# A change to a kernel

A Trainium2 kernel in raw Bass. Each change is traced through the code before it is run; then its result is given, and at the end why.

## The inputs

From the reference program:

~~~python
D_MODEL = 1024
BATCH = 1
SEQ = 512
DEPTH = 1
EPS = 1e-6
POOL_WINDOWS = (2, 4, 8, 16)
POOL_GROUPS = 4
POOL_WIDTH = D_MODEL // 2
POOL_GROUP_DIM = POOL_WIDTH // POOL_GROUPS
DN_HEADS = 8
DN_HEAD_DIM = 128
DN_WIDTH = DN_HEADS * DN_HEAD_DIM
CONV_WIDTH = 4
CHUNK = 64
PEER_HEADS = 8
N_KEYS = 128
N_EXPERTS = N_KEYS * N_KEYS
PEER_TOPK = 16
PEER_HALF = 128
PEER_QUERY_DIM = 2 * PEER_HALF
PEER_BLOCK = 64
SPLIT_POINTS = (
    POOL_WIDTH,
    POOL_WIDTH + 3 * DN_WIDTH,
    POOL_WIDTH + 4 * DN_WIDTH,
    POOL_WIDTH + 4 * DN_WIDTH + DN_HEADS,
    POOL_WIDTH + 4 * DN_WIDTH + 2 * DN_HEADS,
    POOL_WIDTH + 4 * DN_WIDTH + 2 * DN_HEADS + D_MODEL,
)
IN_COLS = POOL_WIDTH + 4 * DN_WIDTH + 2 * DN_HEADS + 2 * D_MODEL
HEAD_DIM = 64
NSA_HEADS = 8
NSA_KV_HEADS = 2
SWA_HEADS = 8
SWA_KV_HEADS = 2
CMP_BLOCK = 32
CMP_STRIDE = 16
CMP_HIDDEN = 256
SLC_BLOCK = 64
N_SELECT = 16
NSA_WINDOW = 512
SWA_WINDOW = 128
Q_BLOCK = 128
RMS_EPS = 1e-6
NEG = -1e30
def setup_inputs(seed=0):
    out = dict(first_inputs(seed))
    for name, value in second_inputs(seed + 1).items():
        if name != "x":
            out[name + "_2"] = value
    return out
def setup_inputs(seed=0):
    import zlib
    import numpy as np
    out = dict(_drawn_inputs(seed))
    spreads = {}
    factors = {'b_ada_2': 4.03, 'g_post_2': 2.67, 'pe_cmp_k_2': 64.0, 'pe_cmp_v_2': 8.0}
    for name, (base, spread) in spreads.items():
        noise = np.random.default_rng([zlib.crc32(name.encode()), seed]).standard_normal(out[name].shape)
        drawn = base * np.exp(spread * noise) if base else spread * noise
        out[name] = __import__('jax').numpy.asarray(drawn.astype(out[name].dtype))
    for name, factor in factors.items():
        out[name] = (out[name] * factor).astype(out[name].dtype)
    return out
~~~

## The kernel

This version passes the check below. Parts that the changes do not touch are left out, as marked.

~~~python
import numpy as np
import concourse.bass as bass
from concourse import mybir
from contextlib import ExitStack
D = 1024
S = 512
P = 128
KT = D // P
TT = S // P
HEADS = 8
HD = 128
TOPK = 16
RING = 8
EPS = 1e-6
EXPERTS_A = 128
GROUP = 4
BLOCK_T = 64
# ... lines 18 to 36 left out
STREAM = {}
# ... lines 38 to 41 left out
    STREAM[_n] = _at
    _at += _w
N_STREAM = _at
class Steps:
    def __init__(self, sem, names):
        self.sem, self.names = sem, names
    def done(self, rnd, name):
        return rnd * len(self.names) + self.names.index(name) + 1
def program(nc, x_in, stream, params_in, consts_in, keys_in, out):
# ... lines 51 to 56 stand in the diff
            return ctx.enter_context(nc.sbuf_tensor(name, [P, cols], dt))
        def sem(name):
            return ctx.enter_context(nc.semaphore(name))
# ... lines 60 to 62 left out
        acts = sb("acts", 2 * KT * S)
        ring_at = -(-nc.sbuf_base // 32) * 32
        ring = sb("ring", RING * 1024)[:, :].rearrange("p (s n) -> p s n", s=RING)
        RS = sb("rstd", S)
        small = sb("small", 1024)
        work_at = -(-nc.sbuf_base // 32) * 32
        work = sb("work", 31600)
        ps = ctx.enter_context(nc.psum_tensor("ps", [P, 8, 512], f32))
        def const(name):
            a, w = CONST[name]
            return consts[:, a:a + w]
        def param(name):
# ... lines 75 to 80 stand in the diff
            v = base[:, at:at + n]
            if len(dims) == 1:
                return v
            names = "abcd"[:len(dims)]
            return v.rearrange(f"p ({' '.join(names)}) -> p {' '.join(names)}", **dict(zip(names, dims)))
        def over(ap, axis, n):
            v = ap.unsqueeze(axis)
            shape = list(v.shape)
            shape[axis] = n
            return v.broadcast_to(shape)
        XT = view(acts, 0, KT, S)
        XN = view(acts, KT * S, KT, S)
        class Region:
            def __init__(self, base, at=0):
                self.base, self.at = base, at
            def take(self, *dims):
                v = view(self.base, self.at, *dims)
                self.at += int(np.prod(dims))
                return v
        sm = Region(small)
        w32 = sm.take(KT)
        ea, beta, a_in, sp_a, sp_b = sm.take(8), sm.take(TT, 8), sm.take(TT, 8), sm.take(TT, 8), sm.take(TT, 8)
        g_log, gc, egc, nbeg = sm.take(TT, 8), sm.take(TT, 8), sm.take(TT, 8), sm.take(TT, 8)
        mod, g_eff = sm.take(24), sm.take(KT)
# ... lines 105 to 107 left out
        zero_exp, zero_v, zero_w, rtok, RS16 = sm.take(8), sm.take(8), sm.take(8), sm.take(TT), sm.take(16)
# ... lines 109 to 126 left out
        r2 = Region(work)
        QP, keys = r2.take(16, S), r2.take(16, P)
        SC, SC2, CAND, CAND2 = r2.take(2, TT, P), r2.take(TT, P), r2.take(TT, 128), r2.take(TT, 128)
        BITS = r2.take(4, 512)
        CAND_FLAT = CAND.rearrange("p c n -> p (c n)")
        V1, I1, I1F = r2.take(TT, 16, TOPK), r2.take(TT, 16, TOPK), r2.take(TT, 16, TOPK)
        TOP, POS, PF = r2.take(TT, 8, TOPK), r2.take(TT, 8, TOPK), r2.take(2, TT, 8, TOPK)
# ... lines 134 to 159 stand in the diff
        r5 = Region(work)
        QA, ZZ, GT2, KD = r5.take(8, S), r5.take(8, S), r5.take(16, S), r5.take(3, 2, S)
        at2 = r5.at
        SQ1 = view(work, 0, KT, S)
        Z_HI, Z_LO = split_at("delta_hi", work_at, 0, KT, S), split_at("delta_lo", work_at, 24 * S, KT, S)
# ... lines 165 to 174 left out
        w_loaded = [sem(f"w_loaded_{s}") for s in range(RING)]
        tile_done = sem("tile_done")
        bank_free = [sem(f"bank_free_{b}") for b in range(4)]
# ... lines 178 to 203 left out
        sc_done, sc_ready, topk_done, cand_ready = (sem(n) for n in (
# ... lines 205 to 207 left out
        turned, turned_read = sem("turned"), sem("turned_read")
        onehot_a, onehot_b, gated_a = sem("onehot_a"), sem("onehot_b"), sem("gated_a")
        ada_rows, ada_turned = sem("ada_rows"), sem("ada_turned")
        token_mm, gate_out = sem("token_mm"), sem("gate_out")
# ... lines 212 to 218 stand in the diff
        dup_done, xc_ready, cb_ready = sem("dup_done"), sem("xc_ready"), sem("cb_ready")
        v_ready, hid_ready, kv_done, kc_ready = sem("v_ready"), sem("hid_ready"), sem("kv_done"), sem("kc_ready")
# ... lines 221 to 235 left out
        def key_cols(kind, i):
            if kind == "cmp":
                return NC_CMP, 0
# ... lines 239 to 247 stand in the diff
            return v.rearrange("p (a s n) -> p a s n", s=2, n=2 ** level)[:, :, side, :]
        IN_TILES, DN_TILES, IN2_TILES, OUT_TILES = 52, 16, 41, 16
        SPLIT_BEFORE = {STREAM["w_in"]: 0, STREAM["dn_up"]: IN_TILES, STREAM["w_in_2"]: IN_TILES + DN_TILES,
                        STREAM["o_nsa"]: IN_TILES + DN_TILES + IN2_TILES}
# ... lines 252 to 254 left out
        @block.sync
        def _(sp):
# ... lines 257 to 269 stand in the diff
        def _(pool):
            g_ = nc.gpsimd
            count = [0]
            def link(ins):
                count[0] += 1
                ins.then_inc(g_chain, 1)
                pool.wait_ge(g_chain, count[0])
# ... lines 277 to 279 left out
            for g in range(4):
                pool.wait_ge(bank_free[g], 1)
                src = XA[:, g, :]
                for x in range(g + 1):
                    dst = pool_tmp[:, x % 2, :]
# ... lines 285 to 293 left out
            for r in range(HEADS // 2):
# ... lines 295 to 314 left out
                for l in range(1, LEVELS):
                    def lk(p, h, s):
# ... lines 317 to 322 left out
                        g_.tensor_tensor(s.lk, s.df, over(m, 1, TT), ALU.mult).then_inc(dG[p].sem, 1)
# ... lines 324 to 326 left out
            for d in range(KT):
                pool.wait_ge(bank_free[d % 4], (60 + d) // 4 + 1)
                g_.tensor_tensor(XN[:, d, :], GT[:, d, :], GT[:, 8 + d, :], ALU.add).then_inc(merged, 1)
            for h in range(8):
# ... lines 331 to 336 left out
                g_.tensor_tensor(CAND[:, :, 64:112].rearrange("p c (a b) -> p c a b", a=12),
                                 over(a[:, :, 4:16], 3, 4), over(b[:, :, 0:4], 2, 12), ALU.add).then_inc(cand_ready, 1)
            with pool.Fori(0, S // 16) as j:
                for u in range(0, 16, 4):
                    pool.wait_ge(onehot_a, j * 4 + (u // 4 + 1))
                    rows = ONE_A[:, u:u + 4, :]
# ... lines 343 to 355 stand in the diff
                pool.wait_ge(w_done, i * 8 + 8)
                load(i * 2 + 3, 1)
            for m in range(124, 129):
                pool.wait_ge(bank_free[m % 4], m // 4 + 1)
# ... lines 360 to 374 left out
            for d in range(KT):
                pool.wait_ge(bank_free[(137 + d) % 4], (137 + d) // 4 + 1)
                g_.tensor_tensor(XN[:, d, :], GT2[:, d, :], GT2[:, 8 + d, :], ALU.add).then_inc(merged, 1)
            pool.wait_ge(dup_done, 64)
        @block.scalar
        def _(act):
            def link(ins):
                a_count[0] += 1
                ins.then_inc(a_chain, 1)
                act.wait_ge(a_chain, a_count[0])
            a_count = [0]
            def take(m, dst, func):
                return nc.scalar.activation(dst, ps[:, m % 4, :], func)
# ... lines 388 to 530 left out
            for t in range(DN_TILES):
                act.wait_ge(tile_done, nd + t + 1)
# ... lines 533 to 537 left out
                else:
                    d = t - KT
                    act.wait_ge(bank_free[d % 4], (68 + d) // 4 + 1)
# ... lines 541 to 543 left out
            for hz in range(17):
                if hz < 16:
                    act.wait_ge(tile_done, STREAM["query"] + hz + 1)
                    take(76 + hz, QP[:, hz, :], ACT.Copy).then_inc(bank_free[hz % 4], 1)
                if hz:
                    q = hz - 1
                    act.wait_ge(sc_done, q + 1)
                    if q >= 2:
# ... lines 552 to 638 stand in the diff
                act.wait_ge(final_part, k + 1)
                square(k, XT, XN)
            root(3)
            n0 = STREAM["w_in_2"]
# ... lines 643 to 647 left out
            for u in range(16):
                act.wait_ge(tile_done, n0 + u + 1)
                tile_high(n0, u + 2, W_HI2)
                take(92 + u, QA[:, u, :] if u < 8 else ZZ[:, u - 8, :], ACT.Copy if u < 8 else ACT.Silu)\
                    .then_inc(bank_free[u % 4], 1)
            with act.Fori(0, 2) as i:
                for u in range(8):
                    act.wait_ge(tile_done, i * 8 + (n0 + 17 + u))
                    tile_high(n0, 18 + u, W_HI2, i)
                    take(108 + u, GT2[:, ds(i * 8 + u, 1), :].rearrange("p o t -> p (o t)"), ACT.Sigmoid)\
                        .then_inc(bank_free[u % 4], 1)
            for u in range(5):
                act.wait_ge(tile_done, n0 + 33 + u)
# ... lines 661 to 677 left out
            def exps(u):
                kind, h = UNITS[u]
                par = u % 3
# ... lines 681 to 689 left out
            def copies(u):
                kind, h = UNITS[u]
                par = u % 2
# ... lines 693 to 734 left out
        def _(dve):
            v = nc.vector
            count = [0]
            def link(ins):
                count[0] += 1
                ins.then_inc(v_chain, 1)
                dve.wait_ge(v_chain, count[0])
# ... lines 742 to 946 left out
            for q in range(16):
                dve.wait_ge(sc_ready, q + 1)
                top16([SC[:, q % 2, c, :] for c in range(TT)], [SC2[:, c, :] for c in range(TT)],
                      [V1[:, c, q, :] for c in range(TT)], [i1u[:, c, q, :] for c in range(TT)], topk_done)
                if q % 2 == 0 and q:
                    pick(q // 2 - 1)
# ... lines 953 to 958 stand in the diff
            bits = [BITS[:, x, :].bitcast(u32) for x in range(4)]
            for dst, op, n in zip(bits, (ALU.logical_shift_right,) * 2 + (ALU.bitwise_and,) * 2, (4, 2, 12, 3)):
                last = v.tensor_scalar(dst, flat, n, None, op)
            link(last)
# ... lines 963 to 970 left out
            for z in range(2):
                rank = PF[:, z, :, :, :].rearrange("p c h k -> p (c h) k")
                idx = I1F.rearrange("p c (h z) j -> p (c h) z j", z=2)[:, :, z, :]
                for j in range(TOPK):
                    v.scalar_tensor_tensor(PICK[z][:, j, :].rearrange("p (n k) -> p n k", k=TOPK), rank, float(j),
                                           over(idx[:, :, j], 2, TOPK), ALU.is_equal, ALU.mult).then_inc(picked, 1)
            dve.wait_ge(ge_ready, 1)
# ... lines 978 to 1052 stand in the diff
            for k in range(KT):
                v.tensor_scalar(XN[:, k, :], XN[:, k, :], mod[:, k:k + 1], None, ALU.add).then_inc(norm_part, 1)
            n0 = STREAM["w_in_2"]
            for t in range(2):
                tile_low(n0, t, W_HI2)
# ... lines 1058 to 1065 left out
            dve.wait_ge(tile_done, STREAM["v_tok"] + 4)
# ... lines 1067 to 1072 left out
            def scale(u):
                kind, h = UNITS[u]
                par = u % 3
# ... lines 1076 to 1100 left out
            def factors(u):
                kind, h = UNITS[u]
                par = u % 3
# ... lines 1104 to 1157 left out
        def _(pe):
            def mm(o, lhsT, rhs, start=True, stop=True):
                return nc.tensor.matmul(o, lhsT, rhs, start=start, stop=stop, skip_group_check=True)
            def weights(n):
                pe.wait_ge(w_loaded[n % RING], 16 * (n // RING + 1))
                return ring[:, n % RING, :]
# ... lines 1164 to 1169 left out
            def three(o, wh, wl, xh, xl, first, last):
                mm(o, wh, xh, first, False)
                mm(o, wh, xl, False, False)
                return mm(o, wl, xh, False, last)
            def project_split(n0, t, m, j, wh, x, i=None):
# ... lines 1175 to 1178 left out
                for k in range(KT):
                    if i is None:
                        pe.wait_ge(xn_lo, 8 * j + k + 1)
                    ks = slice(k * P, (k + 1) * P)
# ... lines 1183 to 1193 left out
            def project_half_split(n0, t, m, k0):
                s = (n0 + t) % RING
                pe.wait_ge(tile_lo, SPLIT_BEFORE[n0] + t + 1)
                for o in range(2):
                    pe.wait_ge(bank_free[(m + o) % 4], (m + o) // 4)
                    for k in range(4):
                        pe.wait_ge(xn_lo, 8 * X_ATTN + k0 + k + 1)
                        ks = slice(o * 512 + k * P, o * 512 + (k + 1) * P)
# ... lines 1202 to 1215 left out
            n0 = STREAM["w_in"]
# ... lines 1217 to 1228 left out
            for c in range(TT):
                cs = slice(c * P, (c + 1) * P)
                for k in range(KT):
                    ks = slice(k * 16, (k + 1) * 16)
# ... lines 1233 to 1322 left out
            for hz in range(17):
                if hz < 16:
                    project(STREAM["query"] + hz, 76 + hz, XN)
                if hz:
                    q = hz - 1
                    pe.wait_ge(bank_free[(76 + q) % 4], (76 + q) // 4 + 1)
                    if q >= 4:
                        pe.wait_ge(sc_ready, q - 3)
# ... lines 1331 to 1338 stand in the diff
                    for c in range(TT):
# ... lines 1340 to 1406 stand in the diff
            for t in range(5):
                project_split(n0, t, 92 + t, X_IN2, W_HI2, (X_HI2, X_LO))
            with pe.Fori(0, 4) as i:
                for u in range(8):
                    project_split(n0, 5 + u, 97 + u, X_IN2, W_HI2, (X_HI2, X_LO), i)
            for j in range(4):
                t, n = 37 + j, STREAM["v_tok"] + j
                pe.wait_ge(tile_lo, SPLIT_BEFORE[n0] + t + 1)
# ... lines 1415 to 1421 left out
                last.then_inc(tile_done, 1)
# ... lines 1423 to 1446 left out
            def scores(u):
# ... lines 1448 to 1450 left out
                p0, t = 64 * (h % 2), h // 2 + (4 if kind == "swa" else 0)
# ... lines 1452 to 1474 left out
            def values(u):
                kind, h = UNITS[u]
                par, p0, t = u % 2, 64 * (h % 2), h // 2 + (4 if kind == "swa" else 0)
# ... lines 1478 to 1544 left out
    one = {k: v[0] for k, v in a.items()}
# ... lines 1546 to 1548 left out
    experts = [down[0]]
# ... lines 1550 to 1555 left out
    stream = np.concatenate([
        tiles(w[:, 0:4608]), tiles(w[:, 4624:6672]), half_tiles(one["w_pool_up"]), tiles(one["w_dn_up"]),
        tiles(one["w_mix_out"]), tiles(one["peer_w_query"]), tiles(one["w_ada_2"]), *experts,
        tiles(w2[:, 0:512]), tiles(w2[:, 1816:2328]), tiles(w2[:, 1304:1816]), tiles(w2[:, 2584:3096]),
        tiles(w2[:, 3096:5144]), tiles(w2[:, 512:768]), tiles(w2[:, 768:896]), tiles(w2[:, 1024:1152]),
        tiles(w2[:, 2328:2456]),
# ... lines 1562 to 1581 left out
    both = np.stack([one["peer_keys_1"], one["peer_keys_2"]], axis=1)
# ... lines 1583 to 1599 left out
~~~

## The check

Each version is built for the chip and then run in the instruction-level simulator with its race detector on. The run must end, and the outputs must be finite and agree with the reference within bounds. A version can fail by a data race, a semaphore race, a deadlock, NaN or inf, wrong values, a read of memory that it has not written, or a refusal by the build. The simulator fills memory that was never written with NaN and refuses most reads of bytes that still belong to an earlier tile.

## Change 1, to the kernel above

~~~diff
--- before.py
+++ after.py
@@ -51,6 +51,7 @@
     f32, u32 = mybir.dt.float32, mybir.dt.uint32
     ALU, ACT, AX = mybir.AluOpType, mybir.ActivationFunctionType, mybir.AxisListType
     ds = bass.ds
+    hidden_dram = nc.dram_tensor("hidden", [EXPERTS_A, P, S], f32).ap()
     gate_dram = nc.dram_tensor("gate_matrix", [S // BLOCK_T, P, EXPERTS_A, BLOCK_T], f32).ap()
     with ExitStack() as ctx:
         def sb(name, cols, dt=f32):
@@ -75,6 +76,7 @@
             a, w = PARAM[name]
             return params[:, a:a + w]
         ident, ones, upper, iota = (const(n) for n in ("ident", "ones", "upper", "iota"))
+        ADA_PART, ADA_BANK = (0, 32, 64), (2, 3, 7)
         def view(base, at, *dims):
             n = int(np.prod(dims))
             assert at + n <= base.shape[1], (at, dims)
@@ -134,26 +136,28 @@
         GSUM = r2.take(TT, 8)
         IDENT_H = nc.alloc_sbuf_tensor_at("ident_half", [P, P], mybir.dt.bfloat16, offset=work_at + 4 * r2.at)[:, :]
         r2.take(64)
-        PICK = [nc.alloc_sbuf_tensor_at(f"pick_{z}", [P, TOPK * 512], mybir.dt.bfloat16, offset=work_at + 4 * 4096 * z)[:, :]
+        PICK_AT = r2.at
+        r2.take(8192)
+        PICK = [nc.alloc_sbuf_tensor_at(f"pick_{z}", [P, TOPK * 512], mybir.dt.bfloat16, offset=work_at + 4 * (PICK_AT + 4096 * z))[:, :]
                 .rearrange("p (j n) -> p j n", j=TOPK) for z in range(2)]
         TR = Region(work, 31600 - 1536)
         I1T, I2T, GTT = TR.take(S), TR.take(S), TR.take(S)
-        r3 = Region(work)
-        ONE_A, ONE_B = r3.take(16, P), r3.take(16, P)
-        ADA_PART = (0, 32)
-        ADA_ROWS = view(work, 0, 16 * P)
-        GB = r3.take(2, EXPERTS_A, BLOCK_T)
         def split_at(name, base, at, *dims):
             t = nc.alloc_sbuf_tensor_at(name, [P, int(np.prod(dims))], mybir.dt.float32r, offset=base + 4 * at)
             return view(t, 0, *dims)
-        UH, UL = split_at("up_hi", work_at, 0, GROUP, 1024), split_at("up_lo", work_at, 4096, GROUP, 1024)
-        WH, WL = (split_at("act_hi", work_at, 8192, 2, GROUP, S), split_at("act_lo", work_at, 12288, 2, GROUP, S))
-        GG = view(work, 16384, 2, 8, GROUP, BLOCK_T)
-        XH, XL = split_at("x_hi", work_at, 20480, KT, S), split_at("x_lo", work_at, 24576, KT, S)
-        GE = view(work, 28672, 2, S)
+        XH, XL = split_at("x_hi", work_at, 0, KT, S), split_at("x_lo", work_at, 4096, KT, S)
         DH, DL = split_at("down_hi", acts_at, KT * S, 2, 1024), split_at("down_lo", acts_at, KT * S + 2048, 2, 1024)
+        r3 = Region(work, 8192)
+        ADA_ROWS = view(work, r3.at, 8 * P)
+        ONE_A, ONE_B = r3.take(16, P), r3.take(16, P)
+        GB = r3.take(2, EXPERTS_A, BLOCK_T)
+        GE = r3.take(2, S)
+        UH, UL = split_at("up_hi", work_at, 8192, 4, 1024), split_at("up_lo", work_at, 12288, 4, 1024)
+        WH, WL = split_at("act_hi", work_at, 16384, 4, S), split_at("act_lo", work_at, 18432, 4, S)
+        HD_IN = view(work, 20480, 2, GROUP, S)
+        GG = view(work, 24576, 2, 8, GROUP, BLOCK_T)
         assert SIDE == 48 * S
-        assert max(r2.at, r3.at) <= 31600 - 1536
+        assert r2.at <= 28672 and r3.at <= 31600 - 1536
         X_LO, RING_LO = split_at("xn_lo", acts_at, KT * S, KT, S), split_at("ring_lo", ring_at, 0, RING, 1024)
         X_HI1, W_HI1 = split_at("xn_hi_1", acts_at, 0, KT, S), split_at("w_hi_1", work_at, IN_HI, 2, 1024)
         BA_HI, BA_LO = split_at("ba_hi", work_at, IN_HI + 2048, KT * 16), split_at("ba_lo", work_at, IN_HI + 2176, KT * 16)
@@ -212,7 +216,11 @@
         gate_written = [sem(f"gate_written_{p}") for p in range(2)]
         gate_loaded = [sem(f"gate_loaded_{p}") for p in range(2)]
         gelu_done, w_done, y_done, acc_done = sem("gelu_done"), sem("w_done"), sem("y_done"), sem("acc_done")
-        x_hi, x_lo, split_hi, split_lo, prod_done = (sem(n) for n in ("x_hi", "x_lo", "split_hi", "split_lo", "prod_done"))
+        hidden_stored = [sem(f"hidden_stored_{p}") for p in range(2)]
+        hidden_loaded = [sem(f"hidden_loaded_{p}") for p in range(2)]
+        x_hi, x_lo, prod_done = (sem(n) for n in ("x_hi", "x_lo", "prod_done"))
+        down_hi, down_lo, up_hi, up_lo = (sem(n) for n in ("down_hi", "down_lo", "up_hi", "up_lo"))
+        ada_read = sem("ada_read")
         w_hi = sem("w_hi")
         norm_part, xn_hi, xn_lo = sem("norm_part"), sem("xn_hi"), sem("xn_lo")
         tile_hi, tile_lo, ba_hi, ba_lo = sem("tile_hi"), sem("tile_lo"), sem("ba_hi"), sem("ba_lo")
@@ -239,9 +247,9 @@
             if kind == "swa":
                 return (2 * P, (i - 1) * P) if i else (P, 0)
             return (i + 1) * P, 0
-        SPLIT_U, SPLIT_D = (6, 8, 10, 11), (4, 5, 7, 9)
-        def down_tile(g, e):
-            return STREAM["experts"] + (e if g == 0 else 8 * g - 4 + e)
+        DOWN0, UP0 = STREAM["experts"], STREAM["experts"] + EXPERTS_A
+        def up_bank(d):
+            return 7 - d
         def nth(base, later):
             return base[0] if later is None else later * base[1] + base[0]
         def pair_side(v, level, side):
@@ -257,13 +265,42 @@
             sp.wait_ge(x_part[3], 16)
             for s in range(RING):
                 sp.dma_start(ring[:, s, :], stream[s, :, :]).then_inc(w_loaded[s], 16)
-            loops = (N_STREAM - RING) // RING
-            with sp.Fori(0, loops) as i:
+            e0 = STREAM["experts"]
+            with sp.Fori(0, e0 // RING) as i:
                 for s in range(RING):
                     sp.wait_ge(tile_done, i * RING + (s + 1))
                     sp.dma_start(ring[:, s, :], stream[ds(i * RING + (RING + s), 1), :, :]
                                  .rearrange("o p n -> p (o n)")).then_inc(w_loaded[s], 16)
-            for n in range(RING * (loops + 1), N_STREAM):
+            def store_hidden(s, p):
+                sp.wait_ge(gelu_done, p * RING + (s + 1))
+                sp.dma_start(hidden_dram[ds(p * RING + s, 1), :, :].rearrange("o p t -> p (o t)"), GE[:, s % 2, :])\
+                    .then_inc(hidden_stored[s % 2], 16)
+            with sp.Fori(0, 15) as p:
+                for s in range(RING):
+                    sp.wait_ge(tile_done, p * RING + (DOWN0 + s + 1))
+                    sp.dma_start(ring[:, s, :], stream[ds(p * 16 + (e0 + 16 + s - (4 if s < 4 else 0)), 1), :, :]
+                                 .rearrange("o p n -> p (o n)")).then_inc(w_loaded[s], 16)
+                    store_hidden(s, p)
+            for s in range(RING):
+                sp.wait_ge(tile_done, DOWN0 + 120 + s + 1)
+                sp.dma_start(ring[:, s, :], stream[e0 + 8 + s + (0 if s < 4 else 4), :, :]).then_inc(w_loaded[s], 16)
+                store_hidden(s, 15)
+            with sp.Fori(0, 14) as p:
+                for s in range(RING):
+                    sp.wait_ge(tile_done, p * RING + (UP0 + s + 1))
+                    sp.dma_start(ring[:, s, :], stream[ds(p * 16 + (e0 + 24 + s + (0 if s < 4 else 4)), 1), :, :]
+                                 .rearrange("o p n -> p (o n)")).then_inc(w_loaded[s], 16)
+            for s in range(RING):
+                sp.wait_ge(tile_done, UP0 + 112 + s + 1)
+                sp.dma_start(ring[:, s, :], stream[e0 + 248 + s, :, :]).then_inc(w_loaded[s], 16)
+            n0 = STREAM["w_in_2"]
+            loops = (N_STREAM - n0) // RING
+            with sp.Fori(0, loops) as i:
+                for s in range(RING):
+                    sp.wait_ge(tile_done, i * RING + (n0 - RING + s + 1))
+                    sp.dma_start(ring[:, s, :], stream[ds(i * RING + (n0 + s), 1), :, :]
+                                 .rearrange("o p n -> p (o n)")).then_inc(w_loaded[s], 16)
+            for n in range(n0 + RING * loops, N_STREAM):
                 sp.wait_ge(tile_done, n - RING + 1)
                 sp.dma_start(ring[:, n % RING, :], stream[n, :, :]).then_inc(w_loaded[n % RING], 16)
         @block.gpsimd
@@ -343,13 +380,18 @@
                     g_.tensor_tensor(rows, rows, over(GTT[:, ds(j * 16 + u, 4)], 2, P), ALU.mult)\
                         .then_inc(gated_a, 1)
             def load(g, par):
+                pool.dma_start(HD_IN[:, par, :, :], hidden_dram[ds(g * GROUP, GROUP), :, :].rearrange("e p t -> p e t"))\
+                    .then_inc(hidden_loaded[par], 16)
                 pool.dma_start(GG[:, par, :, :, :].rearrange("p c e t -> p c (e t)"),
                                gate_dram[:, :, ds(g * GROUP, GROUP), :].rearrange("c p e t -> p c (e t)"))\
                     .then_inc(gate_loaded[par], 16)
             for par in range(2):
                 pool.wait_ge(gate_written[par], 16 * (S // BLOCK_T // 2) + 16)
+                pool.wait_ge(hidden_stored[par], 16 * 4)
             load(0, 0)
             load(1, 1)
+            for par in range(2):
+                pool.wait_ge(hidden_stored[par], 16 * 64)
             with pool.Fori(0, 15) as i:
                 pool.wait_ge(w_done, i * 8 + 4)
                 load(i * 2 + 2, 0)
@@ -552,87 +594,87 @@
                         act.wait_ge(topk_done, q - 1)
                     nc.scalar.activation(SC[:, q % 2, :, :].rearrange("p c t -> p (c t)"), ps[:, 4 + q % 4, :],
                                          ACT.Copy).then_inc(sc_ready, 1)
+                    if q < KT:
+                        nc.scalar.activation(XH[:, q, :], XN[:, q, :], ACT.Copy).then_inc(x_hi, 1)
+            nc.scalar.activation(zero_exp[:, 0:1], ea[:, 0:1], ACT.Copy).then_inc(gate_out, 4)
+            nc.scalar.activation(zero_exp[:, 1:2], ea[:, 0:1], ACT.Copy).then_inc(gate_written[0], 16)
+            nc.scalar.activation(zero_exp[:, 2:3], ea[:, 0:1], ACT.Copy).then_inc(gate_written[1], 16)
+            def high_down(a, i=None):
+                act.wait_ge(w_loaded[a % RING], nth((16 * ((DOWN0 + a) // RING + 1), 32), i))
+                if a >= 2:
+                    act.wait_ge(tile_done, nth((DOWN0 + a - 1, 16), i))
+                nc.scalar.activation(DH[:, a % 2, :], ring[:, a % RING, :], ACT.Copy).then_inc(down_hi, 1)
+            def gelu(a, i=None):
+                act.wait_ge(tile_done, nth((DOWN0 + a + 1, 16), i))
+                if a >= 2:
+                    act.wait_ge(hidden_stored[a % 2], nth((16 * (a // 2), 128), i))
+                nc.scalar.activation(GE[:, a % 2, :], ps[:, a % 2, :], ACT.Gelu).then_inc(gelu_done, 1)
+            def high_up(b, i=None):
+                act.wait_ge(w_loaded[b % RING], nth((16 * ((UP0 + b) // RING + 1), 16), i))
+                if b >= 4:
+                    act.wait_ge(tile_done, nth((UP0 + b - 3, 8), i))
+                nc.scalar.activation(UH[:, b % 4, :], ring[:, b % RING, :], ACT.Copy).then_inc(up_hi, 1)
+            def high_act(b, i=None):
+                act.wait_ge(prod_done, nth((b + 1, 8), i))
+                nc.scalar.activation(WH[:, b % 4, :], HD_IN[:, b // GROUP % 2, b % GROUP, :], ACT.Copy).then_inc(w_hi, 1)
+            act.wait_ge(x_lo, KT)
+            for a in range(2):
+                high_down(a)
             act.wait_ge(gd_ready, 1)
             nc.scalar.activation(TOP.rearrange("p c h k -> p (c h k)"), view(CAND_FLAT, 0, 512), ACT.Exp)\
                 .then_inc(ge_ready, 1)
-            nc.scalar.activation(zero_exp[:, 0:1], ea[:, 0:1], ACT.Copy).then_inc(gate_out, 4)
-            nc.scalar.activation(zero_exp[:, 1:2], ea[:, 0:1], ACT.Copy).then_inc(gate_written[0], 16)
-            nc.scalar.activation(zero_exp[:, 2:3], ea[:, 0:1], ACT.Copy).then_inc(gate_written[1], 16)
-            for n, dst in enumerate((I1T, I2T, GTT)):
-                act.wait_ge(turned, n + 1)
-                nc.scalar.activation(dst, ps[:, 4 + n, :], ACT.Copy).then_inc(turned_read, 1)
-            nc.scalar.activation(XH.rearrange("p k t -> p (k t)"), view(acts, KT * S, KT * S), ACT.Copy)\
-                .then_inc(x_hi, 1)
-            with act.Fori(0, S // BLOCK_T // 2) as cc:
+            act.wait_ge(tile_done, STREAM["ada"] + 24)
+            for p0 in ADA_PART:
+                last = nc.scalar.activation(ADA_ROWS[p0:p0 + 1, :],
+                                            ps[p0:p0 + 1, 2:4, :].rearrange("p b n -> p (b n)"), ACT.Copy)
+            last.then_inc(ada_rows, 1)
+            for a in range(8):
+                high_down(a + 2)
+                gelu(a)
+                for n, dst in enumerate((I1T, I2T, GTT)):
+                    if a == (1, 1, 2)[n]:
+                        act.wait_ge(turned, n + 1)
+                        nc.scalar.activation(dst, ps[:, 4 + n, :], ACT.Copy).then_inc(turned_read, 1)
+            with act.Fori(0, 4) as i:
                 for par in range(2):
-                    act.wait_ge(gate_written[par], cc * 16 + 16)
-                    with act.Fori(0, BLOCK_T // 16) as j:
-                        for q in range(4):
-                            act.wait_ge(token_mm, cc * (32 * 4) + j * 16 + (par * 64 + 4 * (q + 1) + 16))
-                            nc.scalar.activation(
-                                GB[:, par, :, ds(j * 16 + 4 * q, 4)],
-                                ps[:, 4 + q, :].rearrange("p (t i) -> p i t", t=4), ACT.Copy)\
+                    act.wait_ge(gate_written[par], i * 16 + 16)
+                    for x in range(8):
+                        high_down(8 + 8 * par + x + 2, i)
+                        gelu(8 + 8 * par + x, i)
+                        for u in (0, 4):
+                            t = 8 * x + u
+                            act.wait_ge(token_mm, i * 128 + (par * 64 + t + 4 + 16))
+                            nc.scalar.activation(GB[:, par, :, t:t + 4],
+                                                 ps[:, 4 + t // 4 % 4, :].rearrange("p (t i) -> p i t", t=4), ACT.Copy)\
                                 .then_inc(gate_out, 1)
-                    act.wait_ge(gate_out, cc * 32 + (16 * (par + 1) + 4))
-                    act.dma_start(gate_dram[ds(cc * 2 + par, 1), :, :, :].rearrange("o p i t -> p (o i t)"),
+                    act.wait_ge(gate_out, i * 32 + (16 * (par + 1) + 4))
+                    act.dma_start(gate_dram[ds(i * 2 + par, 1), :, :, :].rearrange("o p i t -> p (o i t)"),
                                   GB[:, par, :, :].rearrange("p i t -> p (i t)")).then_inc(gate_written[par], 16)
-            act.wait_ge(tile_done, STREAM["ada"] + 24)
-            for p0, n in zip(ADA_PART, (16, 8)):
-                last = nc.scalar.activation(ADA_ROWS[p0:p0 + 1, 0:n * P],
-                                            ps[p0:p0 + 1, 0:n // 4, :].rearrange("p b n -> p (b n)"), ACT.Copy)
-            last.then_inc(ada_rows, 1)
-            act.wait_ge(x_lo, 1)
-            e0 = STREAM["experts"]
-            def high(n, dst, freed, i):
-                act.wait_ge(w_loaded[n % RING], nth((16 * (n // RING + 1), 32), i))
-                if freed is not None:
-                    act.wait_ge(tile_done, nth((freed + 1, 16), i))
-                nc.scalar.activation(dst, ring[:, n % RING, :], ACT.Copy).then_inc(split_hi, 1)
-            def high_down(g, e, i=None):
-                n = down_tile(g, e)
-                freed = n - 2 if e >= 2 else (down_tile(g - 1, e + 2) if g else None)
-                high(n, DH[:, e % 2, :], freed, i)
-            def high_up(g, e, i=None):
-                n = e0 + 8 * g + 8 + e if g < 31 else e0 + 252 + e
-                high(n, UH[:, e, :], n - 8 if 0 < g < 31 else (n - 4 if g == 31 else None), i)
-            def acts_of(g, e, i=None):
-                act.wait_ge(tile_done, nth((down_tile(g, e) + 1, 16), i))
-                if g or e >= 2:
-                    act.wait_ge(w_done, nth((4 * g + e - 1, 8), i))
-                nc.scalar.activation(GE[:, e % 2, :], ps[:, e % 2, :], ACT.Gelu).then_inc(gelu_done, 1)
-                if g == 0 and e == 0:
-                    for par in range(2):
-                        act.wait_ge(gate_written[par], 16 * (S // BLOCK_T // 2) + 16)
-                act.wait_ge(prod_done, nth((4 * g + e + 1, 8), i))
-                nc.scalar.activation(WH[:, g % 2, e, :], GE[:, e % 2, :], ACT.Copy).then_inc(w_hi, 1)
-            def step(g, i=None):
-                for e in range(GROUP):
-                    high_up(g, e, i)
-                    if e < 2:
-                        high_down(g + 1, e + 2, i)
-                    acts_of(g + 1, e, i)
-                if g < 30:
-                    for e in range(2):
-                        high_down(g + 2, e, i)
-            for e in range(2):
-                high_down(0, e)
-            for e in range(GROUP):
-                if e < 2:
-                    high_down(0, e + 2)
-                acts_of(0, e)
-            for e in range(2):
-                high_down(1, e)
-            act.wait_ge(ada_turned, 1)
-            step(0)
-            step(1)
-            with act.Fori(1, 15) as i:
-                for g in range(2, 4):
-                    step(g, i - 1)
-            step(30)
-            for e in range(GROUP):
-                high_up(31, e)
+            with act.Fori(0, 3) as i:
+                for a in range(72, 88):
+                    high_down(a + 2, i)
+                    gelu(a, i)
+            for par in range(2):
+                act.wait_ge(gate_written[par], 16 * (S // BLOCK_T // 2) + 16)
+            for a in range(120, 128):
+                if a + 2 < EXPERTS_A:
+                    high_down(a + 2)
+                gelu(a)
+                if a >= 124:
+                    high_up(a - 124)
+                    high_act(a - 124)
+            for b in range(4, 12):
+                high_up(b)
+                high_act(b)
+            with act.Fori(0, 14) as i:
+                for b in range(12, 20):
+                    high_up(b, i)
+                    high_act(b, i)
+            for b in range(124, 128):
+                high_up(b)
+                high_act(b)
             for d in range(KT):
-                act.wait_ge(acc_done, 8 * 32 + d + 1)
+                act.wait_ge(acc_done, 8 + d + 1)
                 square(d, XT, XN)
             root(2)
             for k in range(KT):
@@ -953,6 +995,15 @@
             pick(7)
             dve.wait_ge(cand_used, 8)
             dve.wait_ge(topk_done, 16)
+            def low_down(a, i=None):
+                dve.wait_ge(down_hi, nth((a + 1, 16), i))
+                v.tensor_tensor(DL[:, a % 2, :], ring[:, a % RING, :], DH[:, a % 2, :].bitcast(f32), ALU.subtract)\
+                    .then_inc(down_lo, 1)
+            dve.wait_ge(x_hi, KT)
+            for k in range(KT):
+                v.tensor_tensor(XL[:, k, :], XN[:, k, :], XH[:, k, :].bitcast(f32), ALU.subtract).then_inc(x_lo, 1)
+            for a in range(2):
+                low_down(a)
             v.tensor_copy(IDENT_H, ident).then_inc(ident_half, 1)
             link(v.tensor_copy(I1F, i1u))
             flat = posu.rearrange("p c h k -> p (c h k)")
@@ -978,75 +1029,68 @@
             link(v.tensor_reduce(GSUM, TOP, AX.X, ALU.add))
             link(v.reciprocal(GSUM, GSUM))
             v.tensor_tensor(TOP, TOP, over(GSUM, 3, TOPK), ALU.mult).then_inc(gate_ready, 1)
+            low_down(2)
+            dve.wait_ge(ada_turned, 1)
+            for bank, a, b in zip(ADA_BANK, (0, 8, 16), (8, 16, 24)):
+                last = v.tensor_tensor(mod[:, a:b], ps[:, bank, a:b], param("b_ada")[:, a:b], ALU.add)
+            last.then_inc(ada_read, 1)
+            dve.wait_ge(ada_read, 1)
+            v.scalar_tensor_tensor(g_eff, mod[:, 8:16], 1.0, param("g_pre"), ALU.add, ALU.mult)
+            for a in range(3, 10):
+                low_down(a)
             dve.wait_ge(turned_read, 3)
-            with dve.Fori(0, S // 16) as j:
-                for u in range(0, 16, 4):
-                    dve.wait_ge(token_mm, j * 16 + (u + 4))
-                    for one, key, ready in ((ONE_A, I1T, onehot_a), (ONE_B, I2T, onehot_b)):
-                        v.tensor_tensor(one[:, u:u + 4, :], over(iota, 1, 4), over(key[:, ds(j * 16 + u, 4)], 2, P),
-                                        ALU.is_equal).then_inc(ready, 1)
-            e0 = STREAM["experts"]
-            def low(index, n, hi, lo, i):
-                dve.wait_ge(split_hi, nth((index + 1, 16), i))
-                v.tensor_tensor(lo, ring[:, n % RING, :], hi.bitcast(f32), ALU.subtract).then_inc(split_lo, 1)
-            def low_down(g, e, i=None):
-                n = down_tile(g, e)
-                low(e if g == 0 else 8 * (g - 1) + SPLIT_D[e], n, DH[:, e % 2, :], DL[:, e % 2, :], i)
-            def low_up(g, e, i=None):
-                n = e0 + 8 * g + 8 + e if g < 31 else e0 + 252 + e
-                low(8 * g + SPLIT_U[e] if g < 31 else 252 + e, n, UH[:, e, :], UL[:, e, :], i)
-            def weigh(g, e, i=None):
-                if e == 0:
+            with dve.Fori(0, 4) as i:
+                for x in range(16):
+                    for u in (0, 4):
+                        t, slot = 8 * x + u, 8 * (x % 2) + u
+                        dve.wait_ge(token_mm, i * 128 + (t + 4))
+                        for one, key, ready in ((ONE_A, I1T, onehot_a), (ONE_B, I2T, onehot_b)):
+                            v.tensor_tensor(one[:, slot:slot + 4, :], over(iota, 1, 4), over(key[:, ds(i * 128 + t, 4)], 2, P),
+                                            ALU.is_equal).then_inc(ready, 1)
+                    low_down(8 + x + 2, i)
+            with dve.Fori(0, 3) as i:
+                for a in range(72, 88):
+                    low_down(a + 2, i)
+            def product(b, i=None):
+                g = b // GROUP
+                if b % GROUP == 0:
+                    dve.wait_ge(hidden_loaded[g % 2], nth((16 * (g // 2 + 1), 16), i))
                     dve.wait_ge(gate_loaded[g % 2], nth((16 * (g // 2 + 1), 16), i))
-                dve.wait_ge(gelu_done, nth((4 * g + e + 1, 8), i))
-                ge = GE[:, e % 2, :]
-                v.tensor_tensor(ge.rearrange("p (c t) -> p c t", t=BLOCK_T), ge.rearrange("p (c t) -> p c t", t=BLOCK_T),
-                                GG[:, g % 2, :, e, :], ALU.mult).then_inc(prod_done, 1)
-                dve.wait_ge(w_hi, nth((4 * g + e + 1, 8), i))
-                v.tensor_tensor(WL[:, g % 2, e, :], ge, WH[:, g % 2, e, :].bitcast(f32), ALU.subtract)\
-                    .then_inc(w_done, 1)
-            def accumulate(g, i=None):
-                n = e0 + 8 * g + 8 if g < 31 else e0 + 252
-                for d in range(KT):
-                    if d < KT - 1:
-                        dve.wait_ge(y_done, nth((7 * g + d + 1, 14), i))
-                    else:
-                        dve.wait_ge(tile_done, nth((n + 4, 16), i))
-                    dve.wait_ge(acc_done, nth((8 * g + d + 1, 16), i))
-                    v.tensor_tensor(XT[:, d, :], XT[:, d, :], ps[:, 2 + d % 4, :], ALU.add).then_inc(acc_done, 1)
-            def step(g, i=None):
-                for e in range(GROUP):
-                    low_up(g, e, i)
-                    if e < 2:
-                        low_down(g + 1, e + 2, i)
-                    weigh(g + 1, e, i)
-                if g < 30:
-                    for e in range(2):
-                        low_down(g + 2, e, i)
-                accumulate(g, i)
-            dve.wait_ge(x_hi, 1)
-            v.tensor_tensor(XL, XN, XH.bitcast(f32), ALU.subtract).then_inc(x_lo, 1)
-            for e in range(2):
-                low_down(0, e)
-            for e in range(GROUP):
-                if e < 2:
-                    low_down(0, e + 2)
-                weigh(0, e)
-            for e in range(2):
-                low_down(1, e)
-            dve.wait_ge(ada_turned, 1)
-            for bank, a, b in ((6, 0, 16), (7, 16, 24)):
-                last = v.tensor_tensor(mod[:, a:b], ps[:, bank, a:b], param("b_ada")[:, a:b], ALU.add)
-            link(last)
-            link(v.scalar_tensor_tensor(g_eff, mod[:, 8:16], 1.0, param("g_pre"), ALU.add, ALU.mult))
-            with dve.Fori(0, 15) as i:
-                for g in range(2):
-                    step(g, i)
-            step(30)
-            for e in range(GROUP):
-                low_up(31, e)
-            accumulate(31)
-            dve.wait_ge(acc_done, 8 * 32 + 8)
+                h = HD_IN[:, g % 2, b % GROUP, :].rearrange("p (c t) -> p c t", t=BLOCK_T)
+                v.tensor_tensor(h, h, GG[:, g % 2, :, b % GROUP, :], ALU.mult).then_inc(prod_done, 1)
+            def low_up(b, i=None):
+                dve.wait_ge(up_hi, nth((b + 1, 8), i))
+                v.tensor_tensor(UL[:, b % 4, :], ring[:, b % RING, :], UH[:, b % 4, :].bitcast(f32), ALU.subtract)\
+                    .then_inc(up_lo, 1)
+            def low_act(b, i=None):
+                dve.wait_ge(w_hi, nth((b + 1, 8), i))
+                v.tensor_tensor(WL[:, b % 4, :], HD_IN[:, b // GROUP % 2, b % GROUP, :], WH[:, b % 4, :].bitcast(f32),
+                                ALU.subtract).then_inc(w_done, 1)
+            for par in range(2):
+                dve.wait_ge(gate_written[par], 16 * (S // BLOCK_T // 2) + 16)
+            for a in range(120, 128):
+                if a + 2 < EXPERTS_A:
+                    low_down(a + 2)
+                if a >= 124:
+                    for step in (product, low_up, low_act):
+                        step(a - 124)
+            for b in range(4, 12):
+                for step in (product, low_up, low_act):
+                    step(b)
+            with dve.Fori(0, 14) as i:
+                for b in range(12, 20):
+                    for step in (product, low_up, low_act):
+                        step(b, i)
+            for b in range(124, 128):
+                for step in (product, low_up, low_act):
+                    step(b)
+            for d in range(KT):
+                if d < KT - 1:
+                    dve.wait_ge(y_done, d + 1)
+                else:
+                    dve.wait_ge(tile_done, UP0 + EXPERTS_A)
+                v.tensor_tensor(XT[:, d, :], XT[:, d, :], ps[:, up_bank(d), :], ALU.add).then_inc(acc_done, 1)
+            dve.wait_ge(acc_done, 8 + KT)
             norm(2, XT, XT, param("final_norm_w"), final_part)
             dve.wait_ge(final_part, KT)
             link(norm(3, XT, XN, g_eff))
@@ -1331,8 +1375,43 @@
                     for c in range(TT):
                         last = mm(ps[:, 4 + q % 4, c * P:(c + 1) * P], QP[:, q, c * P:(c + 1) * P], keys[:, q, :])
                     last.then_inc(sc_done, 1)
+            for b in range(4):
+                pe.wait_ge(bank_free[b], 23)
+            for t in range(24):
+                w = weights(STREAM["ada"] + t)
+                p0 = ADA_PART[t // 8]
+                for k in range(KT):
+                    last = mm(ps[p0:p0 + 1, 2 + t // 4 % 2, (t % 4) * P:(t % 4 + 1) * P], param("c")[:, k:k + 1],
+                              w[:, k * P:(k + 1) * P], k == 0, k == KT - 1)
+                last.then_inc(tile_done, 1)
+            def hidden(a, i=None):
+                pe.wait_ge(down_lo, nth((a + 1, 16), i))
+                if a >= 2:
+                    pe.wait_ge(gelu_done, nth((a - 1, 16), i))
+                for k in range(KT):
+                    ks = slice(k * P, (k + 1) * P)
+                    last = three(ps[:, a % 2, :], DH[:, a % 2, ks], DL[:, a % 2, ks], XH[:, k, :], XL[:, k, :],
+                                 k == 0, k == KT - 1)
+                last.then_inc(tile_done, 1)
+            def gate_tokens(x, i):
+                for u in range(8):
+                    t, slot = 8 * x + u, 8 * (x % 2) + u
+                    if u % 4 == 0:
+                        pe.wait_ge(gate_out, i * 32 + (t // 4 + 1))
+                        pe.wait_ge(gated_a, i * 32 + (t // 4 + 1))
+                        pe.wait_ge(onehot_b, i * 32 + (t // 4 + 1))
+                    mm(ps[:, 4 + t // 4 % 4, (t % 4) * P:(t % 4 + 1) * P], ONE_B[:, slot, :], ONE_A[:, slot, :])\
+                        .then_inc(token_mm, 1)
+            pe.wait_ge(x_lo, KT)
+            hidden(0)
+            pe.wait_ge(ada_rows, 1)
+            pe.wait_ge(sc_ready, 16)
+            for t in range(24):
+                p0 = ADA_PART[t // 8]
+                last = mm(ps[:, ADA_BANK[t // 8], t:t + 1], ADA_ROWS[p0:p0 + 1, (t % 8) * P:(t % 8 + 1) * P], ones[p0:p0 + 1, 0:1])
+            last.then_inc(ada_turned, 1)
+            hidden(1)
             pe.wait_ge(ident_half, 1)
-            pe.wait_ge(sc_ready, 16)
             for z, bank in ((0, 4), (1, 5)):
                 for j in range(TOPK):
                     pe.wait_ge(picked, z * TOPK + j + 1)
@@ -1340,67 +1419,44 @@
                         last = mm(ps[:, bank, c * P:(c + 1) * P], PICK[z][:, j, c * P:(c + 1) * P], IDENT_H,
                                   j == 0 and c == 0, j == TOPK - 1)
                 last.then_inc(turned, 1)
+            hidden(2)
             pe.wait_ge(gate_ready, 1)
             for c in range(TT):
                 last = nc.tensor.transpose(ps[:, 6, c * P:(c + 1) * P], TOP[:, c, :, :].rearrange("p h k -> p (h k)"), ident)
             last.then_inc(turned, 1)
+            for a in range(3, 8):
+                hidden(a)
             pe.wait_ge(turned_read, 3)
-            def gate_tokens(j):
-                for u in range(16):
-                    if u % 4 == 0:
-                        pe.wait_ge(gate_out, j * 4 + (u // 4 + 1))
-                        pe.wait_ge(gated_a, j * 4 + (u // 4 + 1))
-                        pe.wait_ge(onehot_b, j * 4 + (u // 4 + 1))
-                    mm(ps[:, 4 + u // 4, (u % 4) * P:(u % 4 + 1) * P], ONE_B[:, u, :], ONE_A[:, u, :])\
-                        .then_inc(token_mm, 1)
-            for b in range(4):
-                pe.wait_ge(bank_free[b], 23)
-            for t in range(24):
-                w = weights(STREAM["ada"] + t)
-                p0 = ADA_PART[t // 16]
-                for k in range(KT):
-                    last = mm(ps[p0:p0 + 1, t // 4 % 4, (t % 4) * P:(t % 4 + 1) * P], param("c")[:, k:k + 1],
-                              w[:, k * P:(k + 1) * P], k == 0, k == KT - 1)
+            with pe.Fori(0, 4) as i:
+                for x in range(16):
+                    hidden(8 + x, i)
+                    gate_tokens(x, i)
+            with pe.Fori(0, 3) as i:
+                for a in range(72, 88):
+                    hidden(a, i)
+            for a in range(120, 128):
+                hidden(a)
+            def expert_out(b, i=None):
+                pe.wait_ge(up_lo, nth((b + 1, 8), i))
+                pe.wait_ge(w_done, nth((b + 1, 8), i))
+                for d in range(KT):
+                    if b == 0 and d == KT - 2:
+                        pe.wait_ge(gelu_done, EXPERTS_A)
+                    dd = slice(d * P, (d + 1) * P)
+                    last = three(ps[:, up_bank(d), :], UH[:, b % 4, dd], UL[:, b % 4, dd], WH[:, b % 4, :], WL[:, b % 4, :],
+                                 b == 0, b == EXPERTS_A - 1)
+                    if b == EXPERTS_A - 1 and d < KT - 1:
+                        last.then_inc(y_done, 1)
                 last.then_inc(tile_done, 1)
-                gate_tokens(t)
-            with pe.Fori(24, S // 16) as j:
-                gate_tokens(j)
-            def hidden(g, i=None):
-                for e in range(GROUP):
-                    pe.wait_ge(split_lo, nth((8 * (g - 1) + SPLIT_D[e] + 1 if g else e + 1, 16), i))
-                    if g or e >= 2:
-                        pe.wait_ge(gelu_done, nth((4 * g + e - 1, 8), i))
-                    for k in range(KT):
-                        ks = slice(k * P, (k + 1) * P)
-                        last = three(ps[:, e % 2, :], DH[:, e % 2, ks], DL[:, e % 2, ks], XH[:, k, :], XL[:, k, :],
-                                     k == 0, k == KT - 1)
-                    last.then_inc(tile_done, 1)
-            def expert_out(g, i=None):
-                pe.wait_ge(split_lo, nth((8 * g + SPLIT_U[3] + 1 if g < 31 else 256, 16), i))
-                pe.wait_ge(w_done, nth((4 * g + 4, 8), i))
-                for d in range(KT):
-                    pe.wait_ge(acc_done, nth((8 * g + d + 5, 16), i))
-                    dd = slice(d * P, (d + 1) * P)
-                    for e in range(GROUP):
-                        last = three(ps[:, 2 + d % 4, :], UH[:, e, dd], UL[:, e, dd], WH[:, g % 2, e, :],
-                                     WL[:, g % 2, e, :], e == 0, e == GROUP - 1)
-                        if d == KT - 1:
-                            last.then_inc(tile_done, 1)
-                    if d < KT - 1:
-                        last.then_inc(y_done, 1)
-            hidden(0)
-            pe.wait_ge(ada_rows, 1)
-            for t in range(24):
-                p0 = ADA_PART[t // 16]
-                last = mm(ps[:, 6 + t // 16, t:t + 1], ADA_ROWS[p0:p0 + 1, (t % 16) * P:(t % 16 + 1) * P], ones[p0:p0 + 1, 0:1])
-            last.then_inc(ada_turned, 1)
-            with pe.Fori(0, 15) as i:
-                for g in range(2):
-                    hidden(g + 1, i)
-                    expert_out(g, i)
-            hidden(31)
-            expert_out(30)
-            expert_out(31)
+            pe.wait_ge(ada_read, 1)
+            pe.wait_ge(gate_out, S // 4 + 4)
+            for b in range(8):
+                expert_out(b)
+            with pe.Fori(0, 14) as i:
+                for b in range(8, 16):
+                    expert_out(b, i)
+            for b in range(120, 128):
+                expert_out(b)
             for j in (2, 3):
                 sum_squares(j, XN)
             n0 = STREAM["w_in_2"]
~~~

### Trace

1. The hunks, in order.
- `hidden_dram` [128,128,512] is added.
- `ADA_PART, ADA_BANK = (0,32,64), (2,3,7)`.
- `work` is laid out again: `PICK`, `XH/XL`, `ADA_ROWS`, `ONE_A/B`, `GB`, `GE`, `UH/UL`, `WH/WL`, `HD_IN`, `GG`.
- Semaphores `hidden_stored/loaded`, `down_*`, `up_*`, `ada_read` replace `split_*`.
- `up_bank(d) = 7 - d`.
- SP loads all down tiles, then all up tiles, and stores hidden rows.
- Pool also loads `HD_IN`.
- ACT, DVE and PE run 128 hidden experts (banks 0/1) beside the gate tokens (banks 4..7), then 128 output experts accumulating in 8 banks.

2. Layout. `QP` 0..8192, `keys` ..10240, `SC` ..11264, `SC2` ..11776, `CAND` ..12288, `CAND2` ..12800, `BITS` ..14848, `V1/I1/I1F` ..17920, `TOP/POS/PF` ..19968, `GSUM` ..20000, identity ..20064, `PICK` ..28256. This is under 28672. `r3`: `ONE_A` 8192..10240, `ONE_B` ..12288, `GB` ..28672, `GE` ..29696, under 30064 where `TR` begins. Both asserts hold.

3. Does `XH` overwrite a live `QP`? `XH[:, q]` occupies exactly `QP[:, q]`. ACT writes it after `act.wait_ge(sc_done, q + 1)`, so the scores have read it. `XL[k]` lies on `QP[8+k]`. DVE writes it after `sc_ready` 16 and `x_hi` 8. Both close.

4. `DH/DL` lie on `XN`. ACT reaches `high_down(0)` after `act.wait_ge(x_lo, KT)`, so DVE has finished reading `XN`, and the query matmuls ended before `sc_done` 16. `DL` follows `down_hi`. Closed.

5. `ADA_ROWS` 8192..9216 lies on `keys` and later under `ONE_A`. ACT writes it after `tile_done` ada+24, which follows the score matmuls on PE. DVE writes `ONE_A` after `ada_turned`, so PE has read the rows. For the turned columns, each `p0` has its own bank (2, 3, 7). The Trainium skill's PSUM page warns that different row tiles may not write one bank at once; separate banks avoid it. PE waits `sc_ready` 16 before bank 7 and `ada_rows` before 2 and 3. DVE's read of bank 7 precedes its one-hots, which token 12 needs. Banks 2 and 3 are guarded by `pe.wait_ge(ada_read, 1)`.

6. Tile order. The left-out table is not printed, but the printed counts give 52+4+8+8+16+24 = 112 = `e0`, a multiple of 8. The prefix loop (14 trips) loads up to tile 119, downs 0..7. At p=0: s=0 loads e0+12, old `down_tile(2,0)`; s=4 loads e0+20, `down_tile(3,0)`. At p=14, s=7: e0+247, `down_tile(31,3)`. Ups: e0+8..11 and e0+16..19; p=0 gives e0+24 (group 2) and e0+32 (group 3); the last eight are e0+248..255. All match the old formulas. The next loop waits `n0 - RING + s + 1`, the right predecessor.

7. Can an early DMA count satisfy `hidden_stored`? The skill's DMA page warns about two transfers in flight on one semaphore. `gelu(a)` waits `16 * (a // 2)`, so store a-2 has fully landed before `gelu_done` lets store a issue. One is in flight per parity. Pool's 64 means four full stores, covering groups 0 and 1; its 1024 is 64 full stores. The same gelu wait protects the `GE` slot.

8. Hidden phase deadlock test. ACT does `high_down(0)` and `(1)`, then waits `gd_ready`. DVE does `XL`, `low_down(0)`, `(1)`, then the decode, none of which needs a later ACT step before `ge_ready`. PE: ada, hidden(0), turned ada, hidden(1), picks, hidden(2). Hidden(2) needs `low_down(2)`, after `gate_ready`, and `gelu(0)`; ACT's a=0 trip supplies `high_down(2)`. At a=1 ACT waits turned 2, whose matmuls need only DVE. At a=2 `high_down(4)` needs hidden(2), then turned 3. No cycle.

9. Token loop. With i=0, x=2: DVE's t=16 needs `token_mm` 20; the +16 offset that ACT's wait shows means four tokens, issued by PE at x=0. `low_down(12)` needs `high_down(12)`, which needs hidden(10), which needs `low_down(10)` (x=0) and `gelu(8)`. Clear. Slot `8*(x%2)+u` equals t%16. Per-trip strides: 16 tiles, 32 for `w_loaded`, 128 for `hidden_stored`, all correct. Coverage is 8+64+48+8 = 128. DVE lows reach 73, then 121, then 127.

10. Output phase overlays. `UH` lies on `ONE_A/B`: ACT has seen all tokens complete. `UL`, `WH`, `WL`, `HD_IN`, `GG` lie on `GB`: ACT, DVE and pool each wait `gate_written` 80 (16 + 4×16) on both parities before writing. The one-hot reads by pool ended through `gated_a` on PE.

11. `HD_IN` reload: pool waits `w_done` 8i+4, after all of group 2i's `product`, `high_act`, `low_act`. For b=124, g=31, the wait is 256 = 16 loads of parity 1. `WH` slots have no own reuse wait; `high_up(b)` before each `high_act(b)` waits `UP0 + b - 3`, expert b-4. `WL` follows `w_hi`. At b=0, ACT has issued `high_up(0)` before waiting `prod_done`; DVE's `product(0)` needs only loads. No cycle.

12. PSUM accumulation. Eight groups sit in eight separate banks, start at b=0 only, so no `first_mm` clears another. Before banks 7..4 `gate_out` 132 is met; before banks 1 and 0 comes `gelu_done` 128, placed at `d == KT - 2`. Coverage is 8+112+8. DVE reads bank 7-d after `y_done` d+1 while PE writes the next. `acc_done`: the old final value 264 over 256 adds implies an initial 8; new waits 8+d+1 and 16 agree.

13. `sum_squares(2)` may start after the first square, when only bank 7 has certainly been read. Its bank is in left-out lines, so this stays open; reverse order `7 - d` frees bank 7 first. Removed `link` on `g_eff`: its reader comes after DVE's own later `acc_done` and `final_part` waits, so it is ordered.

14. Weighing: no printed line yields a fault. The riskiest new access is the `HD_IN` load over `GB` from rows just stored; `gate_written` 80 with `hidden_stored` 64/1024 closes it. The remaining doubt is the `sum_squares` bank. Forecast: the version should pass.

Verdict before the run: it passes the check (chance of passing: 77 in 100).

### Result

The version passed the check. It also gave the right result on a Trainium2 chip.

## Why change 1 passed

A near version failed with a data race:

~~~text
PsumBankConflict: PSUM bank conflict (core 0): PE WRITE(ps) and the earlier PE WRITE(ps) both use PSUM bank 2, partitions 0-31, and nothing orders them: the earlier instruction is PE instruction #3239 and engine PE is only synchronized with PE instructions through #3207. PSUM collision: two Tensor Engine matmuls from different row tiles (stationary operands at SBUF partitions 0 and 32, tiling mode 32x128) write the same PSUM bank quadrant (partitions 0-127 and 0-127) without ordering. The PE array runs different row tiles of one tiling mode concurrently; on trn2 this is NRT error 1004 (PSUM_COLLISION) at 4 or more fp32 columns per matmul and silently wrong sums at 1-2 columns.
[cut]
~~~

From that version to this one:

~~~diff
--- before.py
+++ after.py
@@ -77,5 +77,5 @@
             return params[:, a:a + w]
         ident, ones, upper, iota = (const(n) for n in ("ident", "ones", "upper", "iota"))
-        ADA_PART = (0, 32, 64)
+        ADA_PART, ADA_BANK = (0, 32, 64), (2, 3, 7)
         def view(base, at, *dims):
             n = int(np.prod(dims))
@@ -1032,5 +1032,5 @@
             low_down(2)
             dve.wait_ge(ada_turned, 1)
-            for bank, a, b in ((2, 0, 16), (3, 16, 24)):
+            for bank, a, b in zip(ADA_BANK, (0, 8, 16), (8, 16, 24)):
                 last = v.tensor_tensor(mod[:, a:b], ps[:, bank, a:b], param("b_ada")[:, a:b], ALU.add)
             last.then_inc(ada_read, 1)
@@ -1406,11 +1406,11 @@
             hidden(0)
             pe.wait_ge(ada_rows, 1)
+            pe.wait_ge(sc_ready, 16)
             for t in range(24):
                 p0 = ADA_PART[t // 8]
-                last = mm(ps[:, 2 + t // 16, t:t + 1], ADA_ROWS[p0:p0 + 1, (t % 8) * P:(t % 8 + 1) * P], ones[p0:p0 + 1, 0:1])
+                last = mm(ps[:, ADA_BANK[t // 8], t:t + 1], ADA_ROWS[p0:p0 + 1, (t % 8) * P:(t % 8 + 1) * P], ones[p0:p0 + 1, 0:1])
             last.then_inc(ada_turned, 1)
             hidden(1)
             pe.wait_ge(ident_half, 1)
-            pe.wait_ge(sc_ready, 16)
             for z, bank in ((0, 4), (1, 5)):
                 for j in range(TOPK):
@@ -1442,6 +1442,4 @@
                 for d in range(KT):
                     if b == 0 and d == KT - 2:
-                        pe.wait_ge(gelu_done, EXPERTS_A - 1)
-                    if b == 0 and d == KT - 1:
                         pe.wait_ge(gelu_done, EXPERTS_A)
                     dd = slice(d * P, (d + 1) * P)
~~~

The easiest place to break was the turning of the ada rows. Each matmul has one stationary row of `ADA_ROWS` at partition 0, 32 or 64, so three row tiles write PSUM close together on PE. `ADA_PART, ADA_BANK = (0, 32, 64), (2, 3, 7)` with `ps[:, ADA_BANK[t // 8], t:t + 1]` gives every row tile its own bank.

The near version wrote `ps[:, 2 + t // 16, t:t + 1]`: t 0..7 (partition 0) and t 8..15 (partition 32) both landed in bank 2. The message names bank 2 and partitions 0 and 32; its two instructions are likely one from each of those groups. Bank 3 held only t 16..23, from partition 64. The rule, in the message and in the Trainium skill's PSUM page, is that different row tiles of one tiling mode may not write one bank quadrant unordered; PE program order does not suffice. At one column per matmul, both give silently wrong sums as the chip effect.

Bank 7 had held scores, so `pe.wait_ge(sc_ready, 16)` now precedes these matmuls. DVE reads bank 7 before issuing the one-hots that token 12, bank 7's first, needs. `ada_read` guards banks 2 and 3 before the output experts.

The trace in hindsight. The forecast was right. Step 5 decided it: one bank per `p0`, with the row-tile warning cited, which is the very fault of the near version. Recounted: `PICK` ends at 28256, `GE` at 29696, `e0` is 112, the last down is e0+247, `gate_written` reaches 80, `gate_out` 132, and `hidden_loaded` 256 is 16 loads.

Step 13 left the bank of `sum_squares` open because its lines are left out; the passing run settles that for the checker. The initial 8 of `acc_done` in step 12 and the layout before `e0` in step 6 were inferred from printed counts. Step 14 named the `HD_IN` load as riskiest; the near version shows that the ada banks were the place that broke.

To carry over. When a change spreads short-K matmul operands over several start partitions, list for each PSUM bank the stationary start partitions and tiling modes that write it without ordering: two different row tiles of one tiling mode in one bank quadrant collide even though both are PE instructions. Then check that any newly chosen bank has been read by its earlier users and is read before its next writer.
